# A change to a kernel

A Trainium2 kernel in raw Bass. Each change is traced through the code before it is run; then its result is given, and at the end why.

## The inputs

From the reference program:

~~~python
D_MODEL = 1024
BATCH = 1
SEQ = 512
DEPTH = 2
N_MEM = 256
BLOCK_Q = 128
MIX_WIDTH = D_MODEL
MEM_WIDTH = D_MODEL // 4
MAIN_WIDTH = MIX_WIDTH - MEM_WIDTH
MEM_HEADS = 4
MEM_DIM = MEM_WIDTH // MEM_HEADS
MLA_V = 64
MLA_HEADS = MAIN_WIDTH // MLA_V
MLA_NOPE = 64
MLA_ROPE = 32
MLA_QK = MLA_NOPE + MLA_ROPE
Q_LORA = 384
KV_LORA = 256
ROPE_THETA = 10000.0
MAX_POS_OFFSET = 4096
FOX_DIM = 64
FOX_HEADS = MAIN_WIDTH // FOX_DIM
EPS = 1e-6
N_A = (DEPTH + 1) // 2
N_B = DEPTH // 2
A_IN = Q_LORA + KV_LORA + MLA_ROPE + MEM_WIDTH + MIX_WIDTH
B_IN = 3 * MAIN_WIDTH + FOX_HEADS + MEM_WIDTH + MIX_WIDTH
CHUNK = 64
HGRN_BLOCK = 16
SB_BLOCK = 128
N_EVEN = (DEPTH + 1) // 2
N_ODD = DEPTH // 2
A_HEADS = 4
A_DK = 128
A_DV = 128
A_QK = A_HEADS * A_DK
A_V = A_HEADS * A_DV
B_HEADS = 4
B_HD = 128
B_WIDTH = B_HEADS * B_HD
P_EVEN = 2 * A_QK + 2 * A_V + 3 * B_WIDTH
MIX_EVEN = A_V + B_WIDTH
C_HEADS = 8
C_DQK = 64
C_DV = 128
C_QK = C_HEADS * C_DQK
C_V = C_HEADS * C_DV
def setup_inputs(seed=0):
    out = dict(first_inputs(seed))
    for name, value in second_inputs(seed + 1).items():
        if name != "x":
            out[name + "_2"] = value
    return out
def setup_inputs(seed=0):
    import zlib
    import numpy as np
    out = dict(_drawn_inputs(seed))
    spreads = {}
    factors = {'norm_pre': 2.839,
     'norm_post': 4.898,
     'mem_norm': 8.0,
     'q_norm_a': 6.825,
     'kv_norm_a': 4.431,
     'ada_b_2': 2.892,
     'norm_mix_g_2': 8.0,
     'norm_ffn_g_2': 8.0,
     'hgrn_norm_g_2': 8.0,
     'odd_conv_b_2': 64.0,
     'odd_norm_g_2': 64.0,
     'ffn_conv_b_2': 21.402,
     'final_g_2': 8.195,
     'odd_conv_w_2': 5.505}
    for name, (base, spread) in spreads.items():
        noise = np.random.default_rng([zlib.crc32(name.encode()), seed]).standard_normal(out[name].shape)
        drawn = base * np.exp(spread * noise) if base else spread * noise
        out[name] = jnp.asarray(drawn.astype(out[name].dtype))
    for name, factor in factors.items():
        out[name] = (out[name] * factor).astype(out[name].dtype)
    return out
~~~

## The kernel

This version passes the check below. Parts that the changes do not touch are left out, as marked.

~~~python
from contextlib import ExitStack
import numpy as np
import concourse.bass as bass
from concourse import mybir
P = 128
S = 512
NB = S // P
D = 1024
KT = D // P
M = 256
DEPTH = 2
EPS = 1e-6
HEADS = 12
MEM_HEADS = 4
Q_LORA, KV_LORA, ROPE, NOPE = 384, 256, 32, 64
MLA_SCALE = float(NOPE + ROPE) ** -0.5
HD = 64
MAIN = HEADS * HD
FFN = 2816
FT = FFN // P
FFN_PARTS = [(0, 12), (12, 22)]
HG_HEADS = 4
ML_HEADS = 8
GROUP = 32
RING = 3
SPLIT = 2
CHUNK = 256
# ... lines 28 to 33 stand in the diff
F32 = mybir.dt.float32
BF16 = mybir.dt.bfloat16
F32R = mybir.dt.float32r
I32 = mybir.dt.int32
U8 = mybir.dt.uint8
WIDE = [S - P * j for j in range(NB)]
OFF = [0, 512, 896, 1152]
PACK = sum(WIDE)
TRI_BANK = [(0, 0), (1, 0), (2, 0), (2, 256)]
VEC_ROWS = {}
for _tile, _names in enumerate([
# ... lines 45 to 54 left out
VEC_TILES = 4
# ... lines 56 to 62 left out
C_ID, C_ONE, C_NINCL, C_NONE, C_CAUSAL, C_ROT, C_FREQ = 0, 128, 256, 384, 512, 640, 768
C_COLS = 769
HG_LEVELS = [1, 2, 4, 8, 16, 32, 64]
def constants():
# ... lines 67 to 72 left out
    c[:, C_CAUSAL:C_CAUSAL + P] = np.where(i[None, :] <= i[:, None], 0.0, -1e30)
    half = ROPE // 2
    for base in range(0, P, ROPE):
        for r in range(base, base + half):
            c[r + half, C_ROT + r] = -1.0
            c[r, C_ROT + r + half] = 1.0
    freq = np.float32(10000.0) ** (-np.arange(half, dtype=np.float32) / np.float32(half))
# ... lines 80 to 85 left out
    before = np.where(t <= s, -1e30, 0.0).astype(np.float32)
    return np.concatenate([c, m.reshape(P, -1), before], axis=1)
def weight_plan(a):
# ... lines 89 to 92 left out
    ada = [("ada", c[1], KT, CHUNK) for l in range(DEPTH) for c in k8("ada", a["ada_w_2"][l], 0, 6 * D)]
    def add(chunks, behind=()):
        for n, c in enumerate(chunks):
            plan.append(c)
            for _ in range(behind[n] if n < len(behind) else 0):
                plan.append(ada.pop(0))
# ... lines 99 to 123 left out
    def ffn(l):
        w = a["ffn_w_in_2"][l]
        v = a["ffn_w_out_2"][l].rearrange("(t p) n -> p t n", p=P)
        for lo, hi in FFN_PARTS:
            pairs = zip(k8(f"ffn{l}.a", w, lo * P, hi * P), k8(f"ffn{l}.g", w, FFN + lo * P, FFN + hi * P))
            for n, (x, g) in enumerate(pairs):
                add([x, g], (0, 1) if l == 0 else ())
            half = (hi - lo) // 2
            for c in range(0, D, CHUNK):
                add([(f"ffn{l}.out", v[:, t:t + half, c:c + CHUNK], half, CHUNK) for t in (lo, lo + half)],
# ... lines 134 to 138 left out
    assert not ada
# ... lines 140 to 160 left out
        self.eng, self.seen = eng, {}
    def wait_ge(self, sem, value):
        if self.seen.get(sem.name, 0) < value:
            self.eng.wait_ge(sem, value)
            self.seen[sem.name] = value
class Chain:
    def __init__(self, eng, sem):
        self.eng, self.sem, self.n = eng, sem, 0
# ... lines 169 to 173 left out
    def link(self, ins):
        self.step(ins)
        self.settle()
def two_block_kernel(nc, a, out):
    plan = weight_plan(a)
    landing = []
    for n, (_, src, kt, _) in enumerate(plan):
        landing.append((landing[n - RING] if n >= RING else 0) + 16 * (kt if len(src.shape) == 4 else 1))
    with ExitStack() as ctx:
        def sb(name, shape, dt=F32):
            return ctx.enter_context(nc.sbuf_tensor(name, shape, dt))
        def sem(name):
            return ctx.enter_context(nc.semaphore(name))
        banks = [ctx.enter_context(nc.psum_tensor(f"bank{n}", [P, S], F32)) for n in range(8)]
        ssq_bank, mod_bank = banks[ROT], banks[ROT + 1]
        x = sb("x", [P, KT, S])
        ring = sb("ring", [P, RING, KT * CHUNK])
        consts = sb("consts", [P, C_COLS])
        masks = sb("masks", [P, (len(HG_LEVELS) + 1) * P], U8)
        identb = sb("identb", [P, P], BF16)
        causal = sb("causal", [P, P], BF16)
        not_before = sb("not_before", [P, P], BF16)
        vecs = sb("vecs", [P, VEC_TILES * P])
# ... lines 197 to 202 stand in the diff
        early = sb("early", [P, 1])
        token_rs = sb("token_rs", [P, NB])
        mx = sb("mx", [P, 2, NB])
        nmx = sb("nmx", [P, 2, NB])
        rsum = sb("rsum", [P, 2, NB])
        rinv = sb("rinv", [P, 2, NB])
        bf = sb("bf", [16, 2])
        one_hot = sb("one_hot", [P, 2 * GROUP - 1])
        lbt = sb("lbt", [P, 4, HG_HEADS])
        wh = sb("wh", [P, SPLIT, KT * CHUNK], F32R)
        wl = sb("wl", [P, SPLIT, KT * CHUNK], F32R)
        slab = sb("slab", [P, 120 * 256])
        base = nc.sbuf_base - 120 * 1024
        def at(name, kb, *shape, dt=F32):
            return nc.alloc_sbuf_tensor_at(name, [P, *shape], dt, offset=base + int(kb * 1024))
        def pair(name, kh, kl, *shape):
            return at(name + "h", kh, *shape, dt=F32R), at(name + "l", kl, *shape, dt=F32R)
        ident = consts[:, C_ID:C_ID + P]
        ones = consts[:, C_ONE:C_ONE + P]
        nincl = consts[:, C_NINCL:C_NINCL + P]
        nones = consts[:, C_NONE:C_NONE + P]
        ropes = slice(NOPE, NOPE + ROPE)
        rot4 = consts[:, C_ROT:C_ROT + P]
        rot = rot4[ropes, ropes]
        freq = consts[:, C_FREQ:C_FREQ + 1]
        sq_sum = at("sq_sum", 110, S)
        km = at("km", 112, DEPTH, 2, M)
        vm = at("vm", 116, DEPTH, 2, M)
        x_tok, m_tok, vec_tok = at("x_tok", 32, NB, D), at("m_tok", 48, 2, D), at("vec_tok", 56, VEC_TILES, P)
        masks_f, ktok = at("masks_f", 40, (len(HG_LEVELS) + 2) * P), at("ktok", 32, 2, S)
        kwl, kwh = (at(n, kb, DEPTH, KT * CHUNK, dt=F32R) for n, kb in (("kwl", 48), ("kwh", 64)))
        mem_n = at("mem_n", 64, KT, M)
        mh, ml = pair("mem", 80, 88, KT, M)
        xa = pair("xa", 0, 16, KT, S)
        tmp_a = at("tmp_a", 106, 2, S)
        pos_i, posf, turn = at("pos_i", 96, S, dt=I32), at("posf", 98, S), at("turn", 100, S)
        cos, sin = at("cos", 102, S), at("sin", 104, S)
        cq, ckv = at("cq", 48, 3, S), at("ckv", 54, 2, S)
# ... lines 241 to 251 left out
        rows_rs = sq[:, 0, :]
# ... lines 253 to 286 left out
        def vec(name, n=0):
            tile, row, _ = VEC_ROWS[name]
            return vecs[:, tile * P + row + n:tile * P + row + n + 1]
        loaded_x, loaded_m, loaded_masks = sem("loaded_x"), sem("loaded_m"), sem("loaded_masks")
        loaded_c, loaded_p = sem("loaded_constants"), sem("loaded_positions")
        loaded_v = [sem("vectors_by_act"), sem("vectors_by_pool"), sem("vectors_by_sync")]
        landed = [sem(f"chunk_landed{n}") for n in range(RING)]
        filled = sem("banks_filled")
        emptied = {"act": sem("emptied_by_act"), "dve": sem("emptied_by_dve"),
                   "scores": sem("scores_emptied_by_act")}
        sq_ready, sq_used, sq_added = sem("square_ready"), sem("square_summed"), sem("square_pair_added")
        ssq_taken, var_ready, rstd_ready = sem("ssq_taken"), sem("inverse_ready"), sem("rstd_ready")
        wh_ready, wl_ready, w_part = sem("weights_high_part"), sem("weights_low_part"), sem("chunk_part_used")
# ... lines 300 to 306 stand in the diff
        angle_ready, sin_ready = sem("angle_ready"), sem("sin_ready")
        kr_ready, rope_done, kf_ready = sem("rotary_key_ready"), sem("rope_done"), sem("keys_ready")
        f_log, frows_ready, frows_moved = sem("forget_log"), sem("forget_rows"), sem("forget_rows_moved")
        frows_set = sem("unit_rows_set")
        dve_step, act_step = sem("dve_step"), sem("act_step")
        hx_ready, hg_ready = sem("level_ready"), sem("decay_ready")
        lb_diff, lb_exp, lb_ready, hg_set = (sem("lb_difference"), sem("lb_exp"), sem("lb_ready"), sem("hgrn_set"))
        soft_log, soft_ready, soft_masked = sem("softplus_log"), sem("softplus_ready"), sem("softplus_masked")
        stick_sums = sem("stick_sums")
        sq_heads, hg_var, hg_rs = sem("head_squares"), sem("hgrn_variances"), sem("hgrn_scales")
        ga_silu, y_heads = sem("hgrn_gates"), sem("head_output_ready")
# ... lines 318 to 336 left out
        def load_vectors(eng, queue):
            for name, (tile, row, k) in list(VEC_ROWS.items())[queue::3]:
                base, _, l = name.partition("/")
                src = a[base][int(l)] if l else a[base]
                if len(src.shape) > 1:
                    dims = " ".join("abc"[:len(src.shape)])
                    src = src.rearrange(f"{dims} -> ({dims})")
                eng.dma_start(vec_tok[row:row + k, tile, :], src.rearrange("(r p) -> r p", p=P)).then_inc(
# ... lines 345 to 347 left out
        def _(eng):
            pe = Engine(eng)
            owned = {"act": 0, "dve": 0, "scores": 0}
            counts = {"spread": 0, "sq": 0, "sq_sum": 0, "ada": 0, "sum": 0, "hn": 0, "part": 0}
# ... lines 352 to 369 left out
            def warm(count, aside=False, n=S):
                if not count:
                    return
                if aside:
                    pe.wait_ge(ssq_taken, counts["hn"])
# ... lines 375 to 377 left out
                for _ in range(count):
                    eng.matmul(b[:, 0:n], ident, consts[:, 0:n], start=True, stop=True)
            def side(key, owner, last):
                if last is None:
                    pe.wait_ge(ssq_taken, counts["hn"])
# ... lines 383 to 394 left out
            def chunk(stage):
                n = len(chunks)
                name, _, kt, cols = plan[n]
                assert name == stage, (name, stage)
                chunks.append("pe")
                while len(chunks) < len(plan) and plan[len(chunks)][0] == "ada":
                    chunks.append("ada")
                    counts["ada"] += 1
                m = len(released)
                released.append(None)
                pe.wait_ge(wl_ready, m + 1)
                return m, [v[:, m % SPLIT, 0:kt * cols].rearrange("p (t n) -> p t n", t=kt) for v in (wh, wl)]
            def chunk_done(m, part=None):
                released[m] = (filled, len(tiles)) if part is None else (w_part, part)
            def ada_sums(lag):
# ... lines 410 to 421 stand in the diff
                for i, (a_, b_) in enumerate(((0, 0), (0, 1), (1, 0))):
                    w, xx = ws[a_][:, k, cols], xs[b_][:, k, toks]
                    l_, r_ = (xx, w) if swap else (w, xx)
                    mm = eng.matmul(o, l_, r_, start=(first and i == 0), stop=(last and i == 2))
                return mm
            def features(key, owner, ws, cols, xs, kts, ready, n=S):
                b = bank(key, owner)
                for k in range(kts):
                    pe.wait_ge(xl_ready, SPLIT_AT[ready] + k + 1)
                    mm = three(b[0:cols.stop - cols.start, 0:n], ws, cols, xs, k, slice(0, n), k == 0, k == kts - 1)
                done(mm)
            def tokens(key, owner, ws, cols, xs, kts, blk, ready):
                b = bank(key, owner)
                pe.wait_ge(xl_ready, SPLIT_AT[ready] + kts)
                for k in range(kts):
                    mm = three(b[:, 0:cols.stop - cols.start], ws, cols, xs, k, slice(blk * P, (blk + 1) * P),
                               k == 0, k == kts - 1, swap=True)
                done(mm)
            def group_sums(src, groups, first, last):
                for g in groups:
                    mm = eng.matmul(ssq_bank[g * GROUP:(g + 1) * GROUP, 0:P], ones[:, 0:GROUP], src[:, g * P:(g + 1) * P],
                                    start=first, stop=last, skip_group_check=True)
                return mm
            def norm_spread(last_use, groups=NB):
                k = counts["spread"]
                b = bank(("rs", k), last_use)
                pe.wait_ge(rstd_ready, k + 1)
                rows = groups * GROUP
                for g in range(groups):
                    pick = ident[0:rows, g * GROUP:g * GROUP + 1].to_broadcast([rows, P])
                    mm = eng.matmul(b[:, g * P:(g + 1) * P], pick, var[0:rows, k % 2, :], start=(g == 0), stop=(g == groups - 1),
                                    skip_group_check=True)
                done(mm)
                counts["spread"] += 1
            def ssq(t, total):
                i = counts["sq"]
                pe.wait_ge(sq_ready, i + 1)
                if t == 0:
                    pe.wait_ge(ssq_taken, counts["hn"])
                    counts["hn"] += 1
                group_sums(sq[:, i % 2, :], range(NB), t == 0, t == total - 1).then_inc(sq_used, 1)
                counts["sq"] += 1
            def ssq_summed():
                pe.wait_ge(ssq_taken, counts["hn"])
                counts["hn"] += 1
                counts["sq"] += KT - 2
                counts["sq_sum"] += 3
                pe.wait_ge(sq_added, counts["sq_sum"])
# ... lines 470 to 482 left out
            def project(stage, nchunks, owner, ready, xs, tok=False, lag=None, fill=0, t=0):
                warm(fill)
                for _ in range(nchunks):
                    m, ws = chunk(stage)
                    cols = ws[0].shape[2]
                    if tok:
                        for b in range(NB):
                            tokens((stage, t, b), owner, ws, slice(0, cols), xs, KT, b, ready)
                        t += 1
                    elif cols == CHUNK:
                        wide([(stage, t), (stage, t + 1)], owner, ws, xs, KT, ready)
                        t += 2
                    else:
                        features((stage, t), owner, ws, slice(0, cols), xs, KT, ready)
                    chunk_done(m)
                    if lag is not None:
                        ada_sums(lag)
# ... lines 500 to 522 left out
            for k in range(4):
                if k == 2:
                    turn_vectors()
                i = counts["sq"]
                pe.wait_ge(sq_ready, i + 1)
                group_sums(sq[:, i % 2, 0:M], range(2), k == 0, False)
                group_sums(sq[:, i % 2, M:2 * M], range(2), False, k == 3).then_inc(sq_used, 1)
                counts["sq"] += 1
            counts["hn"] += 1
# ... lines 532 to 581 left out
            project("in_a.qm", 1, "act", "x_a", xa, lag=1)
# ... lines 583 to 592 left out
            project("in_a.gate", 4, "act", "x_a", xa, lag=1, fill=3)
# ... lines 594 to 598 left out
            for pairs in (4, 2):
                m, ws = chunk("q_nope")
                for j in range(pairs):
# ... lines 602 to 618 left out
            def attention(l):
                def scores(h):
# ... lines 621 to 623 left out
                    for g, blocks in enumerate(BLOCKS):
                        b = bank(("s", l, h, g), "act")
                        for i in blocks:
                            kd, n, at_col = (NOPE + ROPE, HD + 2)[l], keys(h, i), column(h, i)
                            first, last = i == blocks[0], i == blocks[-1]
                            if h < HEADS:
                                eng.matmul(b[:, at_col:at_col + n], qf[0:kd, h, i * P:n], kf[0:kd, h, 0:n],
                                           start=first, stop=False, skip_group_check=True)
                                mm = eng.matmul(b[:, at_col + i * P:at_col + n], identb[:, :], causal[:, :],
                                                start=False, stop=last, skip_group_check=True)
                            else:
                                g_ = h - HEADS
                                rows = slice(HD * (g_ % 2), HD * (g_ % 2) + HD)
                                mm = eng.matmul(b[:, at_col:at_col + n], qm[rows, g_ // 2, i * P:(i + 1) * P],
                                                km[rows, l, g_ // 2, :], start=first, stop=last,
                                                skip_group_check=True)
                        done(mm)
                def transposes(h):
                    par = h % 2
                    for g, blocks in enumerate(BLOCKS):
# ... lines 644 to 648 left out
                        for i in blocks:
                            for j in range(keys(h, i) // P):
                                src = packed(h, i) + j * P
                                to = column(h, i) + j * P
                                t = eng.transpose(b[:, to:to + P], probs[:, par, src:src + P], ident)
                        done(t)
                def apply(pair, part):
                    heads = (2 * pair, 2 * pair + 1)
                    if part == 0:
                        if pair:
                            wait_emptied(pe, ("o", l, pair - 1))
                        else:
                            pe.wait_ge(ssq_taken, counts["hn"])
# ... lines 662 to 667 left out
                    for j in applied(pair, part):
                        first = j * P if heads[0] < HEADS else 0
                        for h in heads:
                            o = ssq_bank[HD * (h % 2):HD * (h % 2) + HD, first:S]
                            at_col = j * turned(h) + first
# ... lines 673 to 676 left out
                            mm = eng.matmul(o, v, probsT[:, h % TURNED, at_col:at_col + S - first], start=(j == 0),
# ... lines 678 to 754 left out
            k = counts["spread"]
            norm_spread("act")
            b = bank(("token_rs",), "act")
            done(eng.matmul(b[:, 0:NB], var[:, k % 2, :], ident.rearrange("p (g r) -> p g r", r=GROUP)[:, :, 0],
                            start=True, stop=True))
            ada_sums(1)
            project("in_b.v", 3, "act", "x_b", xb, tok=True, lag=1)
            project("in_b.qm", 1, "dve", "x_b", xb, lag=1)
            project("in_b.gate", 3, "dve", "x_b", xb, lag=1, t=2)
            project("in_b.q", 3, "dve", "x_b", xb, lag=1)
            project("in_b.k", 3, "dve", "x_b", xb, lag=1)
# ... lines 766 to 772 left out
            for name in ("qa", "fa"):
                project("even." + name, 2, "act", "x_even", xe, lag=1)
            project("even.ia", 2, "act", "x_even", xe, tok=True, lag=1)
            ada_sums(0)
            def level(name, lhs, rhs):
                for h in range(HG_HEADS):
                    b = bank(name + (h,), "dve")
                    for j in range(NB):
                        c = slice(j * P, (j + 1) * P)
                        mm = eng.matmul(b[:, c], lhs[:, h, c], rhs[:, h, c], start=(j == 0), stop=(j == NB - 1),
                                        skip_group_check=True)
# ... lines 784 to 790 left out
            def outer(n):
                pe.wait_ge(hx_ready, n + 1)
                for h in range(HG_HEADS):
                    b = bank(("lv", n, h), "dve")
                    X = hx[n % 2]
                    if n == len(HG_LEVELS):
                        pairs = [(slice(0, P), 0, slice(P, 2 * P)), (slice(2 * P, 3 * P), P, slice(3 * P, S))]
                    else:
                        pairs = [(slice(0, P), 0, slice(M, S)), (slice(P, 2 * P), M, slice(M, S))]
                    for i, (keys, at_col, toks) in enumerate(pairs):
                        mm = eng.matmul(b[:, at_col:at_col + toks.stop - toks.start], X[:, h, keys], X[:, h, toks],
                                        start=(i == 0), stop=(i == 1), skip_group_check=True)
# ... lines 803 to 824 left out
            def hot(h):
                return one_hot[:, GROUP - 1 - h:2 * GROUP - 1 - h]
            def group(b, g):
                return b[g * GROUP:(g + 1) * GROUP, 0:P]
            def spread(b, rows, h):
                for g in range(NB):
                    pick = ident[:, g * GROUP + h:g * GROUP + h + 1].to_broadcast([P, P])
                    mm = eng.matmul(b[:, g * P:(g + 1) * P], pick, rows, start=(g == 0), stop=(g == NB - 1),
                                    skip_group_check=True)
                return mm
            for h in range(HG_HEADS):
# ... lines 836 to 838 left out
                for j in range(NB):
                    c = slice(j * P, (j + 1) * P)
                    eng.matmul(b[:, c], va[:, j, hs], at_d[:, h, c], start=(j == 0), stop=False, skip_group_check=True)
                eng.matmul(b[:, P:2 * P], va[:, 0, hs], at_1[:, h, 0:P], start=False, stop=False, skip_group_check=True)
                eng.matmul(b[:, 3 * P:S], va[:, 2, hs], at_1[:, h, P:2 * P], start=False, stop=False,
                           skip_group_check=True)
                eng.matmul(b[:, M:S], va[:, 0, hs], at_2[:, h, 0:M], start=False, stop=False, skip_group_check=True)
                done(eng.matmul(b[:, M:S], va[:, 1, hs], at_2[:, h, M:S], start=False, stop=True,
                                skip_group_check=True))
            def stick_scores(h):
                wait_emptied(pe, ("even.kb", 3))
                for j in range(3):
                    zs[j] = bank(("z", h, j), "scores")
                    for i in range(j, NB):
                        nb, c0 = TRI_BANK[i]
                        if nb == j:
                            mm = eng.matmul(zs[j][:, c0:c0 + WIDE[i]], kb[:, h, i * P:(i + 1) * P],
                                            qb[:, h, i * P:S], start=(c0 == 0), stop=(i == NB - 1 or j < 2),
                                            skip_group_check=True)
                    done(mm)
            def stick_later_keys(h):
                pe.wait_ge(soft_masked, h + 1)
                for j in range(NB):
                    src = soft[:, OFF[j]:OFF[j] + WIDE[j]]
                    nb, c0 = TRI_BANK[j]
                    eng.matmul(zs[nb][:, c0:c0 + P], identb[:, :], not_before[:, :], start=False,
                               stop=False, skip_group_check=True)
                    mm = eng.matmul(zs[nb][:, c0:c0 + WIDE[j]], nincl, src, start=False, stop=(j == NB - 1),
                                    skip_group_check=True)
                    for i in range(j):
                        nb, c0 = TRI_BANK[i]
                        lo = c0 + (j - i) * P
                        mm = eng.matmul(zs[nb][:, lo:lo + WIDE[j]], nones, src, start=False,
                                        stop=(j == NB - 1), skip_group_check=True)
# ... lines 873 to 880 left out
            def head_squares():
                b = side(("hs",), "dve", None)
                pe.wait_ge(hot_set, 2)
                for h in range(HG_HEADS):
                    pe.wait_ge(sq_heads, h + 1)
                    for g in range(NB):
                        mm = eng.matmul(group(b, g), hot(h), hq[:, h, g * P:(g + 1) * P], start=(h == 0),
                                        stop=(h == HG_HEADS - 1), skip_group_check=True)
# ... lines 889 to 918 left out
            def out_second(stage, parts, xs, ready, last):
                for c in range(4):
                    bs = [bank(stage + (2 * c + t,), "dve") for t in range(2)]
                    k0 = 0
                    for i in range(parts):
# ... lines 924 to 939 left out
                        if i < parts - 1:
                            mm.then_inc(w_part, 1)
                            counts["part"] += 1
                            chunk_done(m, counts["part"])
                        else:
                            chunk_done(m)
                    if counts["sum"] < 48:
# ... lines 947 to 970 left out
            project("odd.v", 4, "act", "x_odd", xo, tok=True, lag=1)
# ... lines 972 to 979 left out
            def ml_weights(h):
                rows = slice(64 * (h % 2), 64 * (h % 2) + 64)
                for j in range(3):
                    b = bank(("qk", h, j), "dve")
                    for i in range(j, NB):
                        nb, c0 = TRI_BANK[i]
                        if nb == j:
                            mm = eng.matmul(b[:, c0:c0 + WIDE[i]], qkc[rows, 4 + h // 2, i * P:(i + 1) * P],
                                            qkc[rows, h // 2, i * P:S], start=(c0 == 0), stop=(i == NB - 1 or j < 2),
                                            skip_group_check=True)
                    done(mm)
            def ml_apply(h):
# ... lines 992 to 998 left out
                if h == 0:
                    pe.wait_ge(ssq_taken, counts["hn"])
                    pe.wait_ge(hot_set, 2)
                for j in range(NB):
                    for g in range(j, NB):
                        c = OFF[j] + (g - j) * P
                        mm = eng.matmul(group(ssq_bank, g), hot(h), W[:, c:c + P], start=(h == 0 and j == 0),
                                        stop=(h == ML_HEADS - 1 and j == g), skip_group_check=True)
                mm.then_inc(den_summed, 1)
            def ml_squares(h):
                if h == 0:
                    pe.wait_ge(mod_ready, 4)
                pe.wait_ge(sq_heads, HG_HEADS + h + 1)
                for g in range(NB):
                    mm = eng.matmul(group(mod_bank, g), hot(h), hsq[:, h % 2, g * P:(g + 1) * P], start=(h == 0),
                                    stop=(h == ML_HEADS - 1), skip_group_check=True)
# ... lines 1015 to 1047 left out
            for half in range(2):
                for j in range(NB):
                    b = bank(("out", j, half), "dve")
                    pe.wait_ge(out_normed, KT // 2 * (half + 1))
                    for k in range(4):
                        t = eng.transpose(b[:, k * P:(k + 1) * P], out_n[:, 4 * half + k, j * P:(j + 1) * P], ident)
# ... lines 1054 to 1064 left out
        def transposed(eng, who, l, h, owner):
            for g in (0, 1) if owner == "act" else (2,):
# ... lines 1067 to 1069 left out
                for i in BLOCKS[g]:
                    nk, c = keys(h, i) // P, column(h, i)
                    src = b[:, c:c + nk * P].rearrange("p (j q) -> p j q", q=P)
# ... lines 1073 to 1075 left out
                    ins = eng.activation(dst, src, ACT.Copy) if owner == "act" else eng.tensor_copy(dst, src)
                ins.then_inc(emptied[owner], 1)
        @block.sync
        def _(eng):
            sp = Engine(eng)
            eng.dma_start(consts[:, :], a["const_f32"][:, 0:C_COLS]).then_inc(loaded_c, 16)
            eng.dma_start(m_tok[:], a["mem"][0].rearrange("(b p) d -> p b d", p=P)).then_inc(loaded_m, 16)
            load_vectors(eng, 2)
            for n, (name, src, kt, cols) in enumerate(plan):
                if n == DEPTH:
                    eng.dma_start(x_tok[:], a["x"][0].rearrange("(b p) d -> p b d", p=P)).then_inc(loaded_x, 16)
                if n >= RING:
                    user = chunks[n - RING]
                    sp.wait_ge({"pe": wl_ready, "ada": ada_done, "mem": mem_low}[user], chunks[:n - RING + 1].count(user))
                dst = ring[:, n % RING, 0:kt * cols].rearrange("p (t n) -> p t n", t=kt)
                if len(src.shape) == 4:
                    for t in range(kt):
                        eng.dma_start(dst[:, t, :].rearrange("p (h n) -> p h n", h=src.shape[2]), src[:, t]
                                      ).then_inc(landed[n % RING], 16)
                    continue
                eng.dma_start(dst, src).then_inc(landed[n % RING], 16)
            for half in range(2):
                for j in range(NB):
                    wait_emptied(sp, ("out", j, half))
                    cols = slice(half * S, (half + 1) * S)
                    eng.dma_start(out[0, j * P:(j + 1) * P, cols], out_tok[:, j, cols]).then_inc(stored, 16)
            eng.wait_ge(stored, 16 * 2 * NB)
        @block.scalar
        def _(eng):
            act = Engine(eng)
            chain = Chain(eng, act_step)
            used = {"sq": 0, "norm": 0, "w": 0, "n": 0, "added": 0, "summed": 0}
            sq_free = []
            pe_at = [n for n, c in enumerate(plan) if c[0] not in ("ada", "mem.v", "mem.k")]
# ... lines 1110 to 1113 left out
            def split_weights(upto):
                while used["w"] < min(upto, len(released)):
                    m = used["w"]
# ... lines 1117 to 1122 left out
                    used["w"] += 1
# ... lines 1124 to 1134 left out
            def high(src, dst, sem_in=None, value=0):
                if sem_in is not None:
                    act.wait_ge(sem_in, value)
                eng.activation(dst, src, ACT.Copy).then_inc(xh_ready, 1)
            def high_normed(tmp, dst, ts=range(KT)):
                for t in ts:
                    used["n"] += 1
                    high(tmp[:, t % 2, :], dst[0][:, t, :], scaled, used["n"])
            def square(src, t=None):
                i = used["sq"]
                if i >= 2:
                    act.wait_ge(*sq_free[i - 2])
                eng.activation(sq[:, i % 2, :], src, ACT.Square).then_inc(sq_ready, 1)
                used["sq"] += 1
                if t is not None and t < KT - 2:
                    used["added"] += (t % 2 == 0)
                    sq_free.append((sq_added, used["added"]))
                else:
                    used["summed"] += 1 + (t == KT - 2)
                    sq_free.append((sq_used, used["summed"]))
            def root(rows=P):
                k = used["norm"]
# ... lines 1157 to 1159 left out
                used["norm"] += 1
            def load_roots():
                chain.link(eng.activation(early[:, :], ones[:, 0:1], ACT.Sqrt))
# ... lines 1163 to 1176 left out
            root(2 * GROUP)
# ... lines 1178 to 1218 left out
            eng.activation(cs[:, :], vecs[:, 0:KT], ACT.Silu).then_inc(cs_ready, 1)
# ... lines 1220 to 1259 left out
            def out_first(l):
# ... lines 1261 to 1272 left out
                for t in range(KT):
                    if t in SHARED[l]:
                        act.wait_ge(x_shared, SHARED[l].index(t) + 1)
                    else:
                        act.wait_ge(x_added, l * KT + t + 1 - sum(u < t for u in SHARED[l]))
# ... lines 1278 to 1285 left out
            def log_of(z, rows, sem_out):
                chain.link(eng.activation(rows, z, ACT.Abs))
                chain.link(eng.activation(rows, rows, ACT.Exp, scale=-1.0))
# ... lines 1289 to 1324 left out
            def shift(l, part, tmp, dst):
                act.wait_ge(mod_ready, 1 + 2 * l + part // 3)
                for t in range(KT):
                    used["n"] += 1
                    act.wait_ge(scaled, used["n"])
                    col = 48 * l + 8 * part + t
                    eng.activation(dst[0][:, t, :], tmp[:, t % 2, :], ACT.Identity, bias=mod[:, col:col + 1]
# ... lines 1332 to 1356 left out
            def stick_logs(h):
# ... lines 1358 to 1364 left out
                chain.link(eng.activation(lnb[:], lnb[:], ACT.Exp, scale=-1.0))
# ... lines 1366 to 1387 left out
            def out_second(*stage, half=False):
                load_roots()
                for t in range(KT):
                    split_weights(tile_chunk[index[stage + (t,)]] + 2)
                    if half and t == KT - 1:
# ... lines 1393 to 1406 left out
            out_second("even_out", half=True)
# ... lines 1408 to 1444 left out
            for g in range(NB):
                ins = eng.activation(floors[g * GROUP:g * GROUP + 8, :], grow[6][0:8, g * P:(g + 1) * P], ACT.Exp,
# ... lines 1447 to 1481 left out
            og_gate(KT - 2)
            og_gate(KT - 1)
            act.wait_ge(ml_var, 1)
            eng.activation(head_rs, head_rs, ACT.Sqrt).then_inc(ml_rs, 1)
            for t in range(KT):
                wait_emptied(act, ("yb", t))
                high(og[:, t, :], yo[0][:, t, :])
            out_second("odd_out", half=True)
            shift(1, 3, tmp_f, xf)
            ffn(1)
        @block.vector
# ... lines 1493 to 1500 stand in the diff
                    n = ada_at[j]
                    w = ring[:, n % RING, :].rearrange("p (t n) -> p t n", t=KT)
                    dve.wait_ge(cs_ready, 1)
# ... lines 1504 to 1509 stand in the diff
                        ins = eng.scalar_tensor_tensor(out=s, in0=w[:, k, :], scalar=cs[:, k:k + 1], in1=s,
                                                       op0=ALU.mult, op1=ALU.add)
                        if k < KT - 1:
                            chain.link(ins)
                        else:
                            ins.then_inc(ada_done, 1)
                    used["ada"] += 1
            def add_squares(pair):
                i = used["squares"]
                dve.wait_ge(sq_ready, i + 2)
                if pair == 0:
                    ins = eng.tensor_tensor(sq_sum[:, :], sq[:, i % 2, :], sq[:, (i + 1) % 2, :], ALU.add)
                else:
                    dve.wait_ge(sq_added, used["pairs"])
                    chain.link(eng.tensor_tensor(sq_sum[:, :], sq_sum[:, :], sq[:, i % 2, :], ALU.add))
                    ins = eng.tensor_tensor(sq_sum[:, :], sq_sum[:, :], sq[:, (i + 1) % 2, :], ALU.add)
                ins.then_inc(sq_added, 1)
                used["pairs"] += 1
                used["squares"] += 2
            def inverse(count, width, groups=NB, squares=None):
                k = used["norm"]
                used["sq"] += count
                used["squares"] += count if squares is None else squares
                dve.wait_ge(sq_used, used["sq"])
                if k >= 2:
                    peek(dve, ("rs", k - 2))
                rows = slice(0, groups * GROUP)
# ... lines 1537 to 1540 left out
                used["norm"] += 1
            def root_of(k):
                return peek(dve, ("rs", k))
            def scale_by(k, src, dst, gains, ready, n=S):
                rs = root_of(k)
                for t, g in enumerate(gains):
                    eng.scalar_tensor_tensor(out=dst[:, t, 0:n], in0=src[:, t, 0:n], scalar=g, in1=rs[:, 0:n],
                                             op0=ALU.mult, op1=ALU.mult).then_inc(ready, 1)
            def normed(count, width, src, dst, gains, ready, groups=NB, squares=None):
                inverse(count, width, groups, squares)
                scale_by(used["norm"] - 1, src, dst, gains, ready, groups * P)
            def low(src, dst, shift=None):
                used["x"] += 1
                dve.wait_ge(xh_ready, used["x"])
                hi, lo = dst
                hi = hi.bitcast(F32)
                if shift is None:
                    eng.tensor_tensor(lo, src, hi, ALU.subtract).then_inc(xl_ready, 1)
                else:
                    eng.scalar_tensor_tensor(out=lo, in0=src, scalar=shift, in1=hi, op0=ALU.add, op1=ALU.subtract
                                             ).then_inc(xl_ready, 1)
            def lows(src, dst, kts):
                for t in range(kts):
                    low(src[:, t, :], (dst[0][:, t, :], dst[1][:, t, :]))
            def normed_split(gains, tmp, dst, shifts=None, summed=False):
                if summed:
                    inverse(3, D, squares=2)
                else:
                    inverse(KT, D)
                rs = root_of(used["norm"] - 1)
                def tail(t):
                    low(tmp[:, t % 2, :], (dst[0][:, t, :], dst[1][:, t, :]), None if shifts is None else shifts[t])
                for t, g in enumerate(gains):
                    if t >= 2:
                        dve.wait_ge(xl_ready, used["x"])
# ... lines 1576 to 1585 left out
            for n in range(VEC_TILES):
                rows = max(r + k for t, r, k in VEC_ROWS.values() if t == n)
                empty(("vec", n), vecs[:, n * P:n * P + rows], (slice(0, P), slice(0, rows)))
# ... lines 1589 to 1594 left out
            rs = root_of(used["norm"] - 1)
# ... lines 1596 to 1612 left out
            chain.link(eng.tensor_copy(pr, pos_i[:, :]))
            chain.link(eng.tensor_scalar(pr, pr, freq, None, ALU.mult))
            magic = 12582912.0
            chain.link(eng.tensor_scalar(tr, pr, float(1 / (2 * np.pi)), magic, ALU.mult, ALU.add))
            chain.link(eng.tensor_scalar(tr, tr, magic, None, ALU.subtract))
            rest = 2 * np.pi - 6.28125
            mid = float(np.float32(np.round(rest * 2 ** 20) / 2 ** 20))
            chain.link(eng.scalar_tensor_tensor(out=sr, in0=tr, scalar=-6.28125, in1=pr, op0=ALU.mult, op1=ALU.add))
            chain.link(eng.scalar_tensor_tensor(out=sr, in0=tr, scalar=-mid, in1=sr, op0=ALU.mult, op1=ALU.add))
            chain.link(eng.scalar_tensor_tensor(out=sr, in0=tr, scalar=-float(rest - mid), in1=sr, op0=ALU.mult,
                                                op1=ALU.add))
            lim = 3.1415925
            chain.link(eng.tensor_scalar(cr, sr, float(np.pi / 2), None, ALU.add))
            chain.link(eng.tensor_scalar(tr, cr, float(np.pi), 2 * float(np.pi), ALU.is_gt, ALU.mult))
            chain.link(eng.tensor_tensor(cr, cr, tr, ALU.subtract))
# ... lines 1628 to 1633 left out
            eng.tensor_copy(causal[:, :], consts[:, C_CAUSAL:C_CAUSAL + P]).then_inc(const_ready, 1)
# ... lines 1635 to 1640 left out
            def turned_parts(key, src, par, rows):
# ... lines 1642 to 1644 left out
                chain.link(eng.tensor_tensor(rt[rows, 2 + par, :], src, cos[rows, :], ALU.mult))
                wait_emptied(dve, key)
            dve.wait_ge(xl_ready, used["x"])
# ... lines 1648 to 1697 left out
            def out_first(l):
# ... lines 1699 to 1702 left out
                inverse(3, D, squares=2)
                rs = root_of(used["norm"] - 1)
                for t in range(KT + 2 if l == 0 else KT + 1):
                    if t < KT:
                        eng.tensor_tensor(o1[:, t, :], o1[:, t, :], rs[:, :], ALU.mult).then_inc(post_scaled, 1)
                    if l == 0 and t >= 2:
                        used["x"] += 1
                        dve.wait_ge(xh_ready, used["x"])
# ... lines 1711 to 1732 left out
            def log_sigmoid(z, t, lf, s_log):
                dve.wait_ge(s_log, 1)
                chain.link(eng.scalar_tensor_tensor(out=lf, in0=z, scalar=0.0, in1=t, op0=ALU.min, op1=ALU.subtract))
# ... lines 1736 to 1738 left out
            chain.link(eng.memset(fr[5], 1.0))
            chain.link(eng.tensor_tensor_scan(fr[3], fr[5], fr[2], 0.0, ALU.mult, ALU.add))
# ... lines 1741 to 1748 left out
            for name, dst, scale in (("in_b.q", qf, HD ** -0.5), ("in_b.k", kf, 1.0)):
                if dst is kf:
                    dve.wait_ge(frows_moved, 16 * 2 * HEADS)
                for t in range(6):
                    if t % 2 == 0:
                        ada_steps(1)
                    take(dve, (name, t), "dve")
                    scaled_rows((name, t), dst[0:HD, 2 * t, :], slice(0, HD), scale)
                    scaled_rows((name, t), dst[0:HD, 2 * t + 1, :], slice(HD, P), scale).then_inc(emptied["dve"], 1)
            attention(1)
            out_first(1)
# ... lines 1760 to 1767 stand in the diff
                                         op0=ALU.add, op1=ALU.mult).then_inc(mod_ready, 1)
                dve.wait_ge(mod_ready, n + 1)
            modulation(0, 0)
            def modulated(j, l, part, tmp, dst):
                c = 48 * l + 8 * part
                normed_split([gmod[:, j, t:t + 1] for t in range(KT)], tmp, dst,
                             [mod[:, c + t:c + t + 1] for t in range(KT)], summed=(j > 0))
            modulated(0, 0, 0, tmp_e, xe)
            tile, row, _ = VEC_ROWS["hgrn_lb_2"]
            lb_in = vecs[:, tile * P + row:tile * P + row + 4]
            eng.tensor_tensor(lbt[:, 0, :], lb_in, lb_in, ALU.subtract).then_inc(lb_diff, 1)
            dve.wait_ge(lb_exp, 1)
            chain.link(eng.reciprocal(lbt[:, 2, :], lbt[:, 1, :]))
            chain.link(eng.tensor_tensor(lbt[:, 2, :], lbt[:, 1, :], lbt[:, 2, :], ALU.mult))
            chain.link(eng.tensor_tensor(lbt[:, 2, :], lbt[:, 2, :], lbt[:, 2, :], ALU.subtract))
# ... lines 1783 to 1793 left out
            def halves(v, half):
                u = v[:].rearrange("p h (n two m) -> p (h n) two m", two=2, m=half)
                return u[:, :, 0, :], u[:, :, 1, :]
            def level(n):
                half = 1 << n
                X = hx[n % 2]
                xl, xr = halves(X, half)
                kl, _ = halves(hk, half)
                _, qr = halves(hq, half)
                pbl, _ = halves(pb, half)
                _, pfr = halves(pf, half)
# ... lines 1805 to 1808 left out
            def double(n):
                half = 1 << n
                u = pf[:].rearrange("p h (n two m) -> p (h n) two m", two=2, m=half)
                v = pb[:].rearrange("p h (n two m) -> p (h n) two m", two=2, m=half)
                shape = [P, HG_HEADS * S // (2 * half), half]
                chain.settle()
                dve.wait_ge(hx_ready, n + 1)
                chain.link(eng.tensor_tensor(v[:, :, 0, :], v[:, :, 0, :], u[:, :, 1, half - 1:half].to_broadcast(shape),
                                             ALU.mult))
                chain.link(eng.tensor_tensor(u[:, :, 1, :], u[:, :, 1, :], u[:, :, 0, half - 1:half].to_broadcast(shape),
# ... lines 1819 to 1849 left out
            def softplus(h):
# ... lines 1851 to 1853 left out
                for j in range(3):
# ... lines 1855 to 1857 left out
                    ins = eng.scalar_tensor_tensor(out=soft[:, c], in0=b[:, 0:n], scalar=0.0, in1=lnb[:, c],
# ... lines 1859 to 1871 left out
            def out_second(stage, l, part, summed=True, steps=()):
                for t in range(KT):
# ... lines 1874 to 1876 left out
                    eng.scalar_tensor_tensor(out=x[:, t, :], in0=b[:, :], scalar=mod[:, col:col + 1],
# ... lines 1878 to 1883 left out
            def ffn(l):
                name = f"ffn_conv_w_2/{l}"
                dve.wait_ge(pads, l + 1)
                def convolve(t):
# ... lines 1888 to 1892 left out
                    chain.link(eng.tensor_scalar(u, r[:, 0:S], vec(name, t), vec("ffn_conv_b_2", FT * l + t),
                                                 ALU.mult, ALU.add))
                    chain.link(eng.scalar_tensor_tensor(out=u, in0=r[:, 1:1 + S], scalar=vec(name, FT + t),
# ... lines 1896 to 1898 left out
                for part, (lo, hi) in enumerate(FFN_PARTS):
                    for t0 in range(lo, hi + 1, 2):
# ... lines 1901 to 1910 left out
                        if t0 < hi:
                            for t in (t0, t0 + 1):
                                b = take(dve, ("fg", l, t), "dve")
                                dve.wait_ge(gelu_ready, l * FT + t + 1)
                                dve.wait_ge(xl_ready, used["x"])
# ... lines 1916 to 1923 left out
            chain.link(eng.memset(floors, 1.0))
            chain.link(eng.memset(gr[2], 1.0))
            chain.link(eng.tensor_tensor_scan(gr[6], gr[2], gr[3], 0.0, ALU.mult, ALU.add))
            eng.tensor_tensor(gr[4], gr[0], gr[6], ALU.subtract).then_inc(grows_ready, 1)
            dve.wait_ge(grows_ready, 1)
            chain.link(eng.tensor_tensor_scan(gr[5], gr[2], gr[4], 0.0, ALU.mult, ALU.max))
# ... lines 1930 to 1934 left out
            for t in range(KT):
                wait_emptied(dve, ("odd.qk", t))
                u = qkc[:, t, :]
                chain.link(eng.tensor_scalar(u, qk_raw[:, t, 0:S], wcol(0, t), vec("odd_conv_b_2", t),
                                             ALU.mult, ALU.add))
                for k in range(1, 4):
                    ins = eng.scalar_tensor_tensor(out=u, in0=qk_raw[:, t, k:k + S], scalar=wcol(k, t), in1=u,
                                                   op0=ALU.mult, op1=ALU.add)
                    if k < 3:
                        chain.link(ins)
# ... lines 1945 to 1966 left out
            chain.link(eng.scalar_tensor_tensor(out=ds, in0=ds, scalar=EPS, in1=floors, op0=ALU.mult, op1=ALU.max))
            dve.wait_ge(ms_summed, ML_HEADS)
            chain.link(eng.scalar_tensor_tensor(out=rs, in0=mod_bank[:, 0:P], scalar=1.0 / P, in1=ds, op0=ALU.mult,
# ... lines 1970 to 1982 left out
            normed(3, D, x, out_n, [vec("final_g_2", t) for t in range(KT)], out_normed, squares=2)
            for half in range(2):
                for j in range(NB):
                    empty(("out", j, half), out_tok[:, j, half * S:(half + 1) * S])
        @block.gpsimd
        def _(eng):
            pool = Engine(eng)
            low_done = [0]
            pe_at = [n for n, c in enumerate(plan) if c[0] not in ("ada", "mem.v", "mem.k")]
            def low_weights(upto):
                while low_done[0] < min(upto, len(released)):
# ... lines 1994 to 2036 left out
            pool.wait_ge(mod_ready, 1)
# ... lines 2038 to 2043 left out
            eng.memset(one_hot[:, GROUP - 1:GROUP], 1.0).then_inc(hot_set, 1)
# ... lines 2045 to 2112 left out
~~~

## The check

Each version is built for the chip and then run in the instruction-level simulator with its race detector on. The run must end, and the outputs must be finite and agree with the reference within bounds. A version can fail by a data race, a semaphore race, a deadlock, NaN or inf, wrong values, a read of memory that it has not written, or a refusal by the build. The simulator fills memory that was never written with NaN and refuses most reads of bytes that still belong to an earlier tile. The race detector takes semaphore waits and drains, with what follows from them, as order. Queue order serves between TensorE's matmuls and transposes, except in the row-tile case below; on another engine it does not order a compute instruction's write after an earlier compute instruction's read, whatever the distance. It also counts as data races, when nothing orders them, two engines on one PSUM bank and 32-partition quadrant, reads included; two matmuls from different row tiles of one tiling mode into one bank and quadrant; and two Pool instructions in which different Q7 cores both read or both write the same 16 partitions, the cores being counted from each operand's start partition. A wait on an engine's compute instruction covers its earlier compute instructions. Most reads of SBUF or PSUM bytes last written under another tensor's name are refused, padding included.

## Change 1, to the kernel above

~~~diff
--- before.py
+++ after.py
@@ -28,6 +28,8 @@
 ROT = 6
 ADA_UNTIL = (18, 24, 36, 48)
 ACC = 2
+SUMS = 2 * 32
+PLACES = S // SUMS
 ALU = mybir.AluOpType
 ACT = mybir.ActivationFunctionType
 AX_X = mybir.AxisListType.X
@@ -197,6 +199,7 @@
         cs = sb("cs", [P, KT])
         acc = sb("acc", [P, ACC, CHUNK])
         mod = sb("mod", [P, 6 * KT * DEPTH])
+        turned_sums = sb("turned_sums", [P, 2 * SUMS])
         gmod = sb("gmod", [P, 4, KT])
         sq = sb("sq", [P, 2, S])
         var = sb("var", [P, 2, P])
@@ -300,7 +303,7 @@
         wh_half, halved = sem("weights_high_first_half"), []
         xh_ready, xl_ready, scaled = sem("high_part"), sem("low_part"), sem("normed")
         x_added = sem("x_tile_added")
-        ada_done, ada_summed = sem("ada_partial"), sem("ada_summed")
+        ada_done, ada_summed, ada_kept = sem("ada_partial"), sem("ada_summed"), sem("ada_pair_kept")
         cs_ready, mod_ready, const_ready = sem("silu_c_ready"), sem("mod_ready"), sem("bf16_constants")
         nmx_ready, rinv_ready, probs_ready = sem("neg_max_ready"), sem("inverse_sum_ready"), sem("probs_ready")
         last_ready = sem("last_block_ready")
@@ -410,12 +413,13 @@
                 while counts["sum"] < counts["ada"] - lag:
                     j = counts["sum"]
                     pe.wait_ge(ada_done, j + 1)
-                    taken = sum(j >= n for n in ADA_UNTIL)
-                    if taken:
-                        pe.wait_ge(mod_ready, taken)
-                    for half in range(2):
-                        mm = eng.matmul(mod_bank[:, 2 * j + half:2 * j + half + 1],
-                                        acc[:, j % ACC, half * P:(half + 1) * P], ones[:, 0:1], start=True, stop=True)
+                    if j >= PLACES:
+                        pe.wait_ge(ada_kept, (j - PLACES) // 2 + 1)
+                    src = acc[:, j % ACC, :].rearrange("p (h g c) -> p g h c", h=2, g=NB)
+                    at_col = SUMS * (j % PLACES)
+                    for g in range(NB):
+                        mm = eng.matmul(mod_bank[g * GROUP:(g + 1) * GROUP, at_col:at_col + SUMS], ones[:, 0:GROUP],
+                                        src[:, g], start=True, stop=True, skip_group_check=True)
                     mm.then_inc(ada_summed, 1)
                     counts["sum"] += 1
             def three(o, ws, cols, xs, k, toks, first, last, swap=False):
@@ -1493,8 +1497,17 @@
         def _(eng):
             dve = Engine(eng)
             chain = Chain(eng, dve_step)
-            used = {"sq": 0, "norm": 0, "ada": 0, "x": 0, "squares": 0, "pairs": 0}
+            used = {"sq": 0, "norm": 0, "ada": 0, "x": 0, "squares": 0, "pairs": 0, "kept": 0}
             ada_at = [n for n, c in enumerate(plan) if c[0] == "ada"]
+            def keep_sums(upto):
+                while used["kept"] + 2 <= upto:
+                    j = used["kept"]
+                    dve.wait_ge(ada_summed, j + 2)
+                    at_col = SUMS * (j % PLACES)
+                    chain.link(eng.transpose(turned_sums[:, :], mod_bank[:, at_col:at_col + 2 * SUMS]))
+                    eng.tensor_copy(mod[:, 2 * j:2 * j + 4], turned_sums.rearrange("p (n r) -> p n r", r=GROUP)[:, :, 0]
+                                    ).then_inc(ada_kept, 1)
+                    used["kept"] += 2
             def ada_steps(count):
                 for _ in range(count):
                     j = used["ada"]
@@ -1504,6 +1517,7 @@
                     dve.wait_ge(landed[n % RING], landing[n])
                     if j >= ACC:
                         dve.wait_ge(ada_summed, j - ACC + 1)
+                        keep_sums(j - ACC + 1)
                     s = acc[:, j % ACC, :]
                     chain.link(eng.tensor_scalar(s, w[:, 0, :], cs[:, 0:1], None, ALU.mult))
                     for k in range(1, KT):
@@ -1760,8 +1774,9 @@
             def modulation(l, half):
                 n = 2 * l + half
                 cols = slice(24 * n, 24 * n + 24)
-                dve.wait_ge(ada_summed, ADA_UNTIL[n])
-                chain.link(eng.tensor_tensor(mod[:, cols], mod_bank[:, cols], vecs[:, P + 24 * n:P + 24 * n + 24], ALU.add))
+                keep_sums(ADA_UNTIL[n])
+                dve.wait_ge(ada_kept, ADA_UNTIL[n] // 2)
+                chain.link(eng.tensor_tensor(mod[:, cols], mod[:, cols], vecs[:, P + 24 * n:P + 24 * n + 24], ALU.add))
                 tile, row, _ = VEC_ROWS[("norm_mix_g_2", "norm_ffn_g_2")[half]]
                 g = vecs[:, tile * P + row + 8 * l:tile * P + row + 8 * l + 8]
                 eng.scalar_tensor_tensor(out=gmod[:, n, :], in0=mod[:, 24 * n + 8:24 * n + 16], scalar=1.0, in1=g,
~~~

### Trace

1. The diff, hunk by hunk:
   - Constants `SUMS` = 64 and `PLACES` = 512 // 64 = 8.
   - New SBUF tensor `turned_sums` [128, 128] fp32, 512 bytes per partition.
   - New semaphore `ada_kept`.
   - PE `ada_sums`: the `mod_ready` wait becomes an `ada_kept` wait for j >= 8. Two one-column matmuls into `mod_bank` become four matmuls, one per 32-partition group, each 64 columns wide.
   - DVE: counter `kept` and `keep_sums`, which transposes 128 columns of `mod_bank` into `turned_sums` and copies four columns into `mod`.
   - `ada_steps` calls `keep_sums(j - ACC + 1)` after its `ada_summed` wait.
   - `modulation` calls `keep_sums`, waits `ada_kept`, and adds the vectors to `mod` in place.

2. Space. In bytes per partition: x 16384, ring 24576, consts 3076, masks 1024, three bf16 tiles 768, vecs 2048, cs 32, acc 2048, mod 384, gmod 128, sq 4096, var 1024, early to bf 156, one_hot 252, lbt 64, wh and wl 32768, slab 122880. That makes 211708. Adding 512 gives 212220, and rounding the odd sizes up to 32 adds about 100. The Trainium skill's SBUF page puts about 208 KiB, 212992 bytes, as usable. It fits by a few hundred bytes. `base` follows `nc.sbuf_base`, so the overlay tensors move with `slab`.

3. Shapes and arithmetic. `acc[:, j % ACC, :]` has 256 columns, split as h=2, g=4, c=32. `src[:, g]` is [128, 2, 32], 64 moving columns, and the output is [32, 64]. Every row of group g holds, at column 32h + c, the sum over partitions of `acc` column 128h + 32g + c. For j=0 the place is columns 0:64; for j=1, 64:128; for j=7, 448:512; for j=8, 0:64 again. All stay in one 2 KiB bank.

4. Transpose. The pair (j, j+1) gives four 32-column blocks. A VectorE transpose works on independent 32×32 blocks, so partition 32g + c, column 32·blk + r receives input row 32g + r, column 32·blk + c. Taking r=0 gives the sum for output feature 32g + c. Block 0 is (j, h=0), block 1 is (j, h=1), and blocks 2 and 3 belong to j+1; they land in `mod[:, 2j:2j+4]`. The old columns were 2j + half, on partition 32g + c. The mapping agrees. VectorE may read fp32 from PSUM, and the output is in SBUF, so no engine is kept from its memory. The pair starts at an even j, so the largest place is 384:512, inside the bank.

5. Accumulation bits. Each matmul has start and stop set and never accumulates. Its clearing reaches only its own quadrant in this bank, and bits are cleared, not data. Earlier places keep their values. The group matmuls use all 128 rows and differ in column tile, so no row-tile conflict arises.

6. Reuse of a place. PE sum j=8 waits `ada_kept` >= 1, so pair (0,1) is copied before columns 0:64 are overwritten. For j=9 the value is (1)//2+1 = 1, right for place 1. For j=10 it is 2, for j=47 it is 39//2+1 = 20, which covers pair (38,39). The bytes are guarded.

7. Can the waits close a cycle? At DVE step j=9, the wait is `ada_summed` >= 8, then `keep_sums(8)`; pairs through (6,7) are kept. PE sum 8 needs only `ada_kept` 1, which step 3 produced. `modulation(0, 0)` needs sums through 17 and `ada_kept` 9; sum 17 needs `ada_kept` 5, obtained from earlier steps. No cycle appears. The values 18, 24, 36 and 48 are even, so each pair loop reaches its bound.

8. Chain on DVE. `chain.link` of the transpose settles before the copy reads `turned_sums`. The next transpose overwrites `turned_sums` after that copy has read it. Is that write ordered after the read? The copy increments `ada_kept`, and no DVE wait on it stands between successive `keep_sums` calls inside `ada_steps`. The following `chain.link` calls settle on later DVE instructions; a wait on an engine's compute instruction covers its earlier compute instructions, so the `tensor_scalar` link closes it there. In `modulation` consecutive pairs would lack that cover if more than one pair were outstanding; how many are depends on how far the steps have gone, in part in left-out lines.

9. Whole-bank exclusion. Does PE stay out of `mod_bank` while DVE transposes from it? The transpose reads all four quadrants, and each sum writes all four. The skill's PSUM page says two engines on one bank and quadrant collide even at disjoint columns, so byte guards are not enough.

10. By hand. DVE step 2 (j=2) waits `ada_summed` >= 1, calls `keep_sums(1)`, which keeps nothing, and its last instruction raises `ada_done` to 3. DVE step 3 waits `ada_summed` >= 2, then `keep_sums(2)` waits `ada_summed` >= 2 and transposes columns 0:128. PE sum 2 waits `ada_done` >= 3, which step 2 already gave, and takes no `ada_kept` wait because 2 < 8. It writes columns 128:192 of the same bank. Nothing in these lines puts sum 2 before the transpose, since that needs a count of 3, or after it, since that needs `ada_kept` 1.

11. Middle and late trips. At step 11, `keep_sums(10)` transposes pair (8,9). PE sum 10 waits `ada_done` 11, given by step 10, and `ada_kept` >= 2, pair (2,3). Again unordered. At step 47, pair (44,45) is read while sum 46 needs only `ada_done` 47 and `ada_kept` 20. The removed `mod_ready` wait had kept PE off the bank during DVE's reads in `modulation`; the new wait trails by up to four pairs.

12. Could tile waits order them by accident? In the `in_b.q` loop, DVE does `ada_steps(1)` before `take`, and PE calls `ada_sums(1)` after its chunk's tiles. A take covers only the PE work before that tile's fill, while PE sum j-1 may follow it. Some placements are left out, but an accidental order would have to hold at every odd step.

13. Forecast. The value mapping and place reuse hold. The first fault expected is a PSUM bank conflict on `mod_bank` between the PE sum matmuls and the DVE transpose in `keep_sums`, met from step 3 on. Lesser doubts are the multi-pair reuse of `turned_sums` and the builder's acceptance of the operand shapes.

Verdict before the run: it fails with a data race (chance of passing: 10 in 100).

### Result

The version failed with a data race.

~~~text
PsumBankConflict: PSUM bank conflict (core 0): PE WRITE(bank7) and the earlier DVE READ(bank7) both use PSUM bank 7, partitions 0-31, and nothing orders them: the earlier instruction is DVE instruction #344 and engine PE is only synchronized with DVE instructions through #343.
Prior Instruction I-13400 : DVE StreamTranspose wait:S[ada_summed]>=2 out=[dt.float32@turned_sums_set:[[128, 128], [1, 128]]] in=[dt.float32@bank7_set:[[512, 128], [1, 128]]]  update:S[dve_step]++1
Current Instruction I-2044 :  PE Matmult wait:S[ada_partial]>=3 out=[dt.float32@bank7_set+128:[[512, 32], [1, 64]]] in=[dt.float32@acc_set:[[512, 128], [128, 2], [1, 32]], dt.float32@consts_set+128:[[769, 128], [1, 32]]] start_tensor_calc=True stop_tensor_calc=True tile_size=(128, 32) tile_position=(0, 0) 
~~~

## Trying a fix

Step 10 found this: DVE #344 is the `StreamTranspose` of pair (0,1), started at `ada_summed` 2. The PE `Matmult` at `bank7` column 128 is sum 2, waiting only `ada_partial` 3. PE must wait until every finished pair is kept: `ada_kept` >= `j // 2`.

~~~diff
--- before.py
+++ after.py
@@ -414,6 +414,5 @@
                     j = counts["sum"]
                     pe.wait_ge(ada_done, j + 1)
-                    if j >= PLACES:
-                        pe.wait_ge(ada_kept, (j - PLACES) // 2 + 1)
+                    pe.wait_ge(ada_kept, j // 2)
                     src = acc[:, j % ACC, :].rearrange("p (h g c) -> p g h c", h=2, g=NB)
                     at_col = SUMS * (j % PLACES)
~~~

The transpose of pair p follows sum 2p + 1 and now precedes sum 2p + 2, so the bank alternates, and every place is still guarded. The risk is a deadlock: an even sum j now needs DVE to enter step j + 1, where the old pair is kept. A lag of 1 means that chunk is already counted, but left-out lines decide whether DVE reaches it before needing later PE work. Chance of passing: 70 in 100.

The patched version passed the check.

The run passed: bank conflict and feared deadlock are both absent (not run on a chip). The added order is what the bank needs. It takes away no running ahead over the eight places. Sum j already waited for `ada_done` j + 1, so DVE had finished step j with its `keep_sums(j - 1)`, and only the newest finished pair could be unkept. The patch orders that pair before each even sum. `PLACES` still rotates columns, but guards nothing further. The forecast ties the keep to step j + 1; for sums 18, 24 and 36 the call in `modulation` can serve instead. No other printed place needs mending.

## Why change 1 failed

The deciding rule is on the Trainium skill's PSUM page: two engines on one bank and quadrant collide even at disjoint columns. The original kernel read these sums from the bank only in `modulation`, after `ada_summed` reached `ADA_UNTIL[n]`, and later sums waited on `mod_ready`. On trn2 a collision raises `PSUM_COLLISION` and can return wrong data if the accesses overlap in time, so a run on the chip can go wrong too (not run).

The trace in hindsight. The forecast was right, by the true cause, and step 10 decided it.

Step 11, "trails by up to four pairs", holds when counted from the pair being written: sum 46 belongs to pair 23, and `ada_kept` 20 covers only through pair 19. Three completed pairs lie between them, but `ada_done` 47 already covers pairs 20 and 21, since step 46 called `keep_sums(45)`. Only pair 22, sums (44,45), was left unordered.

Step 8 left open how many pairs are outstanding in `modulation`, and step 13 repeated the doubt; the printed lines settle it. The 18 sums that `modulation(0, 0)` needs require DVE step 17, which already ran `keep_sums(16)`. At most one pair remains, and the even bounds 24, 36 and 48 give the same.

Step 12 rested on left-out placements. The pass of the patched version settles the doubt about operand shapes, since it leaves the transpose, the copy and the matmuls as the change wrote them.

To carry over. When a change makes one engine access a PSUM bank while another engine keeps using it, check that waits, or what follows from them, order every such pair of accesses by bank and quadrant, since guards on reused columns alone need not keep the two engines apart.
